# A change to a kernel

A Trainium2 kernel in raw Bass. Each change is traced through the code before it is run; then its result is given, and at the end why.

## The inputs

From the reference program:

~~~python
D_MODEL = 1024
BATCH = 1
SEQ = 256
DEPTH = 2
N_MEM = 256
N_MIXERS = 2
D_MIX = D_MODEL
XA_HEADS = 4
XA_HEAD_DIM = D_MODEL // 16
D_XA = XA_HEADS * XA_HEAD_DIM
D_TOK = D_MIX - D_XA
CONV_WIDTH = 3
ML_HEADS = 4
ML_HEAD_DIM = D_TOK // ML_HEADS
ML_CHUNK = 64
QK_CONV_WIDTH = 4
D_FF = 256 * int(math.ceil(8 * D_MODEL / 3 / 256))
LN_EPS = 1e-5
DEEPNORM_ALPHA = (2.0 * DEPTH) ** 0.25
DEEPNORM_BETA = (8.0 * DEPTH) ** -0.25
N_CONV_LAYERS = (DEPTH + 1) // 2
N_MLSTM_LAYERS = DEPTH // 2
D_IN_CONV = 3 * D_TOK + D_XA
D_IN_MLSTM = 4 * D_TOK + 2 * ML_HEADS + D_XA
DEPTH_2 = 1
CHUNK = 64
MAX_STREAM_CHUNKS = 64
POOL_WINDOWS = (2, 4, 8, 16)
POOL_GROUPS = len(POOL_WINDOWS)
D_POOL = D_MODEL // 2
POOL_GW = D_POOL // POOL_GROUPS
D_CONV = D_MODEL // 2
CONV_WIDTH_2 = 31
N_HEADS = 8
QK_NOPE = 64
QK_ROPE = 32
V_HEAD = 64
Q_LORA = 384
KV_LORA = 256
ROPE_THETA = 10000.0
Q_BLOCK = 128
N_BRANCH = 3
OFF_CONV = D_POOL
OFF_Q = OFF_CONV + 2 * D_CONV
N_EXPERTS = 16
def setup_inputs(seed=0):
    out = dict(first_inputs(seed))
    for name, value in second_inputs(seed + 1).items():
        if name != "x":
            out[name + "_2"] = value
    return out
def setup_inputs(seed=0):
    import zlib
    import numpy as np
    out = dict(_drawn_inputs(seed))
    spreads = {}
    factors = {'head_norm_g': 4.162,
     'b_gate_2': 2.727,
     'conv_b_2': 3.393,
     'conv_ln_g_2': 3.398,
     'conv_ln_b_2': 8.0,
     'q_norm_g_2': 8.0,
     'kv_norm_g_2': 4.369,
     'ln2_b_2': 2.796,
     'pool_scale_2': 5.841}
    for name, (base, spread) in spreads.items():
        noise = np.random.default_rng([zlib.crc32(name.encode()), seed]).standard_normal(out[name].shape)
        drawn = base * np.exp(spread * noise) if base else spread * noise
        out[name] = jnp.asarray(drawn.astype(out[name].dtype))
    for name, factor in factors.items():
        out[name] = (out[name] * factor).astype(out[name].dtype)
    return out
~~~

## The kernel

This version passes the check below. Parts that the changes do not touch are left out, as marked.

~~~python
import collections
import math
from contextlib import ExitStack
import numpy as np
import concourse.bass as bass
from concourse import mybir
from concourse.alu_op_type import AluOpType as ALU
D = 1024
T = 256
FF = 2816
NEXP = 16
NG = 4
# ... lines 13 to 20 left out
def weight_tiles():
    tiles = []
    def ffn(gate, up, down, gi, ui, di, chunks, up0, late=None):
# ... lines 24 to 33 left out
    def rows(name, idx, blocks, n0, n1, step=2):
        for k in range(0, blocks, step):
            tiles.append((name, idx, k, k + step, n0, n1))
# ... lines 37 to 54 left out
    tiles.append(("w_in_mlstm", (0,), 0, 8, 3072, 3080))
    tiles.append(("w_in_mlstm", (0,), 0, 8, 3080, 3336))
    rows("w_in_mlstm", (0,), 8, 1536, 2304)
    for j in range(3):
        for part in range(2):
            n = 768 * part + 256 * j
            tiles.append(("w_in_mlstm", (0,), 0, 8, n, n + 256))
    rows("w_in_mlstm", (0,), 8, 2304, 3072)
# ... lines 63 to 70 stand in the diff
            tiles.append(("w_in_2", (0,), 0, 8, n, n + 256))
    tiles.append(("w_uq_2", (0,), 0, 3, 0, 512))
    tiles.append(("w_uq_2", (0,), 0, 3, 512, 768))
    tiles.append(("w_ukv_2", (0,), 0, 2, 0, D))
    def gates(b):
        for j in range(4):
            n = 2208 + 1024 * b + 256 * j
            tiles.append(("w_in_2", (0,), 0, 8, n, n + 256))
# ... lines 79 to 91 left out
    for e in range(NEXP + 1):
        if e < NEXP:
            rows("exp_w_up_2", (0, e), 8, 0, D)
        if e:
            for n in range(2):
                tiles.append(("exp_w_down_2", (0, e - 1), 0, 4, 512 * n, 512 * n + 512))
    return tiles
def tile_width(t):
# ... lines 100 to 106 stand in the diff
    POFF[_n] = (_o, _o + _w)
    _o += _w
NPAR = _o
# ... lines 110 to 112 left out
AR = 10500
class Signal:
    def __init__(self, sem, step=1):
        self.sem, self.step, self.value, self.after, self.dry = sem, step, 0, {}, True
    def up(self, *events):
        self.value += self.step
        for event in events:
            self.after[event] = self.value
        return self.sem, self.step
    def at(self, *event):
        return self.sem, self.after.get(event, self.step) if self.dry else self.after[event]
    def now(self):
        return self.sem, max(self.value, self.step)
    def mark(self, *event):
        self.after[event] = self.value
    def knows(self, *event):
        return event in self.after
Pass = collections.namedtuple("Pass", "pe act dve whi_made wlo_made")
class Need:
    def __init__(self, e):
        self.e, self.met = e, {}
    def wait_ge(self, sem, value):
        if self.met.get(id(sem), 0) < value:
            self.e.wait_ge(sem, value)
            self.met[id(sem)] = value
# ... lines 138 to 144 left out
class Stream:
# ... lines 146 to 151 left out
    def tile(self, look=LOOK):
        self.upto(self.taken + look)
        self.taken += 1
    def ahead(self, look=LOOK):
        self.upto(self.taken + look - 1)
    def rows(self, ntile, hook={}, tail=False, opened=False):
        for group in row_groups(ntile, tail, opened):
            if not (opened and group[0] == 0):
                for i in range(len(group)):
                    self.tile(LOOK - i)
            for j in group:
                if j in hook:
                    hook[j]()
# ... lines 165 to 171 left out
def blocks(ap, n):
    return ap.rearrange("p (b n) -> p b n", n=n)
def flat3(z):
    return z.rearrange("p b n -> p (b n)")
# ... lines 176 to 179 left out
    def __init__(self, ar, at=0):
        self.ar, self.at = ar, at
    def take(self, n):
        self.at += n
        assert self.at <= AR, self.at
        return self.ar[:, self.at - n:self.at]
def program(nc, A, out):
# ... lines 187 to 190 left out
    with ctx:
        def sb(name, shape, dt=f32):
            return ctx.enter_context(nc.sbuf_tensor(name, shape, dt))
        def sem(name):
            return ctx.enter_context(nc.semaphore(name))
# ... lines 196 to 201 left out
        xhi, xlo = xs[:, 0, :, :], xs[:, 1, :, :]
        mhi = sb("mhi", [128, 8, T], f32r)
        mlo = sb("mlo", [128, 8, T], f32r)
# ... lines 205 to 208 left out
        par = sb("par", [128, NPAR])
# ... lines 210 to 219 left out
        cs = sb("cs", [128, 2, 2, 16])
        gsel = sb("gsel", [128, 2, T], f32r)
        tsel = sb("tsel", [128, 2, T], f32r)
        ar = sb("ar", [128, AR])
        bank_t = [ctx.enter_context(nc.psum_tensor(f"psw{i}", [128, 512], f32)) for i in range(4)]
        bank_t += [ctx.enter_context(nc.psum_tensor(f"psy{i}", [128, 512], f32)) for i in range(4)]
        def P(name, a=0, b=None):
            lo, hi = POFF[name]
            return par[:, lo + a:(hi if b is None else lo + b)]
        ident = P("ident")
        gbv = gb[:, :, :].rearrange("p a d -> p (a d)")
        pe, act, dve, pool = [Signal(sem(n)) for n in ("s_pe", "s_act", "s_dve", "s_pool")]
        whi_made, wlo_made = Signal(sem("s_whi")), Signal(sem("s_wlo"))
        pe2, act2, dve2 = [Signal(sem(n)) for n in ("o_pe", "o_act", "o_dve")]
        whi_made2, wlo_made2 = Signal(sem("o_whi")), Signal(sem("o_wlo"))
        main = Pass(pe, act, dve, whi_made, wlo_made)
        over = Pass(pe2, act2, dve2, whi_made2, wlo_made2)
        raw_in = [Signal(sem(f"s_raw{i}"), 16) for i in range(NR + 2)]
# ... lines 238 to 245 stand in the diff
            offs.append(offs[-1] + 128 * tile_width(t))
        main_tiles = len(tiles)
        expert0 = next(i for i, t in enumerate(tiles) if t[0] == "exp_w_up_2")
        offs = offs[:-1] + offs[expert0:-1]
        tiles = tiles + tiles[expert0:]
        more0 = next(i for i, t in enumerate(tiles) if t[0] == "w_router_2") + 5
# ... lines 252 to 255 left out
        place = {}
# ... lines 257 to 267 left out
        cosA = cs[:, 0, :, :]
        sinA = cs[:, 1, :, :]
# ... lines 270 to 276 left out
        arena = Arena(ar)
# ... lines 278 to 283 left out
        arena = Arena(ar)
# ... lines 285 to 305 left out
        gin = ar[:, 0:2 * D]
        arena = Arena(ar)
        va_s = ar[:, 0:1024].rearrange("p (t h n) -> p t h n", t=2, h=8)
        cq = arena.take(2 * 384).rearrange("p (t n) -> p t n", t=2)
        ck = arena.take(2 * 288).rearrange("p (t n) -> p t n", t=2)
        ss = arena.take(8)
        hfl = hf[:, :, :, :].rearrange("p a b n -> p (a b n)")
# ... lines 313 to 323 stand in the diff
        dwt = P("conv_dw").rearrange("p (b w) -> p b w", w=31)
        more = arena.take(2 * T)
# ... lines 326 to 331 stand in the diff
        G2 = [gb[:, s, 512 * h:512 * h + 512] for s in range(2) for h in range(2)]
        gate_t = (G0, G1, G2)
# ... lines 334 to 340 stand in the diff
        sq = zc[:, :, 0:256]
        pTr = kT[:, 0, :, :]
        pp = blocks(ar[:, 0:2 * D], D)
        arena = Arena(ar, 2 * D)
        pbc = arena.take(NG * T).rearrange("p (e n) -> p e n", e=NG)
        sel4 = arena.take(NG * 128)[0:NG].rearrange("p (e n) -> p e n", e=NG)
        earlier = arena.take(128)
# ... lines 348 to 390 left out
        def tensor(e):
# ... lines 392 to 394 left out
            def mm(o, l, rr, start, stop):
                return e.matmul(o, l, rr, start=start, stop=stop)
            def tr(o, i, n):
                return e.transpose(o, i, ident[0:n, 0:n])
            class Tile:
                def __init__(self, name, n0=None, made=wlo_made):
                    self.i = i = st["tile"]
                    t = tiles[i]
                    assert t[0] == name and (n0 is None or t[4] == n0), (t, name, n0)
                    st["tile"] += 1
                    self.kb, self.k0, self.n, self.made, self.cuts = t[3] - t[2], t[2], t[5] - t[4], made, part_cuts(t)
                    self.hi, self.lo = tile_views(i)
                def wait(self, k):
                    need.wait_ge(*self.made.at(self.i, sum(k >= c for c in self.cuts[1:])))
                def used(self):
                    return ("tile", self.i)
# ... lines 411 to 416 left out
            def bank(*key):
                st["bank"] += 1
                return claim((st["bank"] - 1) % 4, *key)
            def x_rows(n, t=None):
                def wait(k):
                    for t_ in range(2) if t is None else [t]:
                        need.wait_ge(*dve.at("xT", n, k // 4, t_))
                return wait
# ... lines 425 to 433 left out
            def pair(key, w, hi, lo, wait, m=128):
                b = bank(*key)
                for j in range(w.n // m):
                    ins = cols(b[0:m, 256 * j:256 * j + 256], w, m * j, m, hi, lo, wait)
                ins.then_inc(*pe.up(("bank", key), w.used()))
# ... lines 439 to 451 left out
            def rows_of(w, t, hi, lo, k0, mine, start, stop, wait, done=()):
                for i, outs in enumerate([[o] for o in mine] if stop else [mine]):
                    for k in range(w.kb):
                        w.wait(k)
                        wait(k0 + k)
                        lh, ll = hi[:, k0 + k, 128 * t:128 * t + 128], lo[:, k0 + k, 128 * t:128 * t + 128]
                        st_, en = start and k == 0, stop and k == w.kb - 1
                        for o, c0, c1 in outs:
                            mm(o, lh, w.hi[:, k, c0:c1], st_, False)
                        for o, c0, c1 in outs:
                            mm(o, lh, w.lo[:, k, c0:c1], False, False)
                        for o, c0, c1 in outs:
                            ins = mm(o, ll, w.hi[:, k, c0:c1], False, en)
                    if i < len(done):
                        ins.then_inc(*pe.up(*done[i]))
            def big_rows(tag, name, ntile, hi, lo, wait, splits=((0, 512), (512, 1024)), n0=None, hook={}, tail=False, opened=None):
# ... lines 468 to 470 left out
                for group in row_groups(ntile, tail, opened):
                    begun = opened and group[0] == 0
                    ws = opened["w"] if begun else [Tile(name, n0) for _ in group]
                    for t in range(1 if begun else 0, 2):
                        for j, w in zip(group, ws):
                            stop = j == ntile - 1
                            done = [[("y", tag, t, i)] for i in range(2)] if stop else [[]]
# ... lines 478 to 484 left out
            def open_half(f, ws, t, wait):
                b = bank("open", f, t)
                for i, w in enumerate(ws):
                    done = ([("bank", ("open", f, t))] if i else []) + ([w.used()] if t else [])
# ... lines 489 to 497 left out
            def ffn(f, n, opened=None):
# ... lines 499 to 521 left out
                ws = [Tile("ffn_w_down"), Tile("ffn_w_down")]
# ... lines 523 to 585 left out
            def mlstm_mixer():
# ... lines 587 to 604 left out
                def attend(h):
                    rows = [(192 * h, 192 * h + 128), (192 * h + 128, 192 * h + 192)] if h % 2 == 0 else [
# ... lines 607 to 673 left out
            open_half(3, opened, 0, x_rows(5, 0))
# ... lines 675 to 678 left out
            latents = {"w": [Tile("w_in_2"), Tile("w_in_2")], "y": [claim(4 + j, "y", "latent", j) for j in range(2)]}
            for j, w in enumerate(latents["w"]):
                rows_of(w, 0, xhi, xlo, w.k0, [(latents["y"][i][:, 0:c1 - c0], c0, c1) for i, (c0, c1) in enumerate(latent)], j == 0, False,
# ... lines 682 to 689 stand in the diff
                    need.wait_ge(*dve.at("lat", 1, i))
# ... lines 691 to 699 stand in the diff
                for t in range(2):
                    rows_of(w, t, mhi[:, 4:7, :], mlo[:, 4:7, :], 0, [(y[2 * t + i][:, 0:wdt], 0, wdt)], True, True,
                            lambda k: need.wait_ge(*dve.at("latT", 1, 1)), [[("uq", i), w.used()]] if t else ())
            y = [bank("y", "ukv", j) for j in range(4)]
            w = Tile("w_ukv_2")
            for t in range(2):
                rows_of(w, t, hhi[:, 0, :, :], hlo[:, 0, :, :], 0, [(y[2 * t + i][:, :], 512 * i, 512 * i + 512) for i in range(2)], True, True,
                        lambda k: need.wait_ge(*dve.at("latT", 1, 1)), [[("y", "ukv", t, 0)], [("y", "ukv", t, 1)] + ([w.used()] if t else [])])
            gate = {"n": 0}
            def gate_half():
                n, j, f = gate["n"] // 8, gate["n"] // 2 % 4, gate["n"] % 2
                gate["n"] += 1
                if f == 0:
                    gate["w"] = Tile("w_in_2", 2208 + 1024 * n + 256 * j)
                w, b = gate["w"], bank("gate", n, j, f)
                ins = cols(b[:, 0:256], w, 128 * f, 128, xhi, xlo, x_rows(6))
                ins.then_inc(*pe.up(("bank", ("gate", n, j, f)), *([w.used()] if f else [])))
            def project(name, hi, lo, wait, banks):
                for j in range(2):
                    w = Tile(name, 512 * j)
                    for f in range(4):
# ... lines 721 to 742 stand in the diff
                ins.then_inc(*pe.up(("bank", ("qkT", h))))
            def scores(h):
# ... lines 745 to 750 left out
            def turn_p(h):
# ... lines 752 to 755 left out
                ins.then_inc(*pe.up(("bank", ("pT", h))))
            def values(h):
# ... lines 758 to 762 left out
                need.wait_ge(*act.at("pT", h))
# ... lines 764 to 798 left out
            project("mla_proj_2", mhi[:, 0:4, :], mlo[:, 0:4, :], lambda k: need.wait_ge(*dve.at("headsT", 1)),
                    [claim(4 + j, "y", "mla", j) for j in range(4)])
            project("conv_proj_2", mhi[:, 4:8, :], mlo[:, 4:8, :], lambda k: need.wait_ge(*dve.at("convT")),
# ... lines 802 to 947 left out
        def scalar(e):
            need = Need(e)
            def took(key):
                return ("empty", key)
            def copy(o, i, **k):
                return e.activation(o, i, ACT.Copy, **k)
# ... lines 954 to 963 left out
            def from_bank(key, o, i, *events, **k):
                need.wait_ge(*pe.at("bank", key))
                copy(o, i(place[key]), **k).then_inc(*act.up(took(key), *events))
            def flat(b):
# ... lines 968 to 1058 left out
            def mlstm_mixer():
# ... lines 1060 to 1068 left out
                def weights(h):
# ... lines 1070 to 1073 left out
                    e.activation(wt[:, h, 256:384], b[:, 128:256], ACT.Exp, bias=ac[:, 1, h:h + 1],
                                 scale=-1.0).then_inc(*act.up(("decay", h), took(("decay", h))))
# ... lines 1076 to 1092 left out
                def states(h):
                    b = place["states", h]
                    need.wait_ge(*dve.at("den", h))
                    for t in range(2):
                        copy(hb[:, t, h, :], b[:, 256 * t:256 * t + 192],
                             scale=den[:, 1, h, t:t + 1]).then_inc(*act.up(("hb", h, t), *([took(("states", h))] if t else [])))
# ... lines 1099 to 1128 left out
            def rotary():
# ... lines 1130 to 1132 left out
                e.activation(cosA, cw[:, 3, :, :], ACT.Sin).then_inc(*act.up(("cs",)))
            need.wait_ge(*xT_in.at("xT"))
            copy(xhi[:, 0:4, :], xTr[:, 0:4, :]).then_inc(*act.up(("xhi", 0, 0, 0), ("xhi", 0, 0, 1)))
            w.upto(0)
            need.wait_ge(*xT2_in.at("xT"))
            copy(xhi[:, 4:8, :], xTr[:, 4:8, :]).then_inc(*act.up(("xhi", 0, 1, 0), ("xhi", 0, 1, 1)))
# ... lines 1139 to 1176 left out
            w.rows(4, opened=True)
            for t in range(2):
                need.wait_ge(*pe.at("y", "latent", t, 1))
                for i, wdt in ((0, 384), (1, 256)):
                    if t or i:
# ... lines 1182 to 1190 stand in the diff
                    copy(mhi[:, 4 + k, :] if i == 0 else hhi[:, 0, k, :], place["latentT", i, k][:, 0:256],
                         scale=P(g, k, k + 1)).then_inc(*act.up(("lathi", i, k)))
            for j in range(2):
                w.tile()
                w.tile()
                need.wait_ge(*pe.at("bank", ("glu", 1, j)))
# ... lines 1197 to 1202 stand in the diff
                for t in range(2):
                    o = qf[:, t, :, :].rearrange("p h n -> p (h n)")[:, 512 * i:512 * i + wdt]
                    copy(o, place["y", "uq", 2 * t + i][:, 0:wdt]).then_inc(*act.up(("qf", i, t), took(("y", "uq", 2 * t + i))))
            w.rows(1)
            for t in range(2):
                need.wait_ge(*pe.at("y", "ukv", t, 1))
                for i in range(2):
# ... lines 1210 to 1215 stand in the diff
                gate["n"] += 1
                if f == 0:
                    w.tile()
                blk = 8 * n + 2 * j + f
                need.wait_ge(*pe.at("bank", ("gate", n, j, f)))
                e.activation(gate_t[n][j][:, 256 * f:256 * f + 256], place["gate", n, j, f][:, 0:256], ACT.Identity if n else ACT.Sigmoid,
                             bias=P("b_gate", blk, blk + 1)).then_inc(*act.up(("gate", n, j), took(("gate", n, j, f))))
            def gate_sigmoid(n, j):
# ... lines 1224 to 1242 stand in the diff
                for t, (c0, c1) in enumerate(halves):
                    ins = e.activation(S[h % 3][:, c0:c1], S[h % 3][:, c0:c1], ACT.Exp, bias=mx_s[:, 2 * h + t:2 * h + t + 1],
# ... lines 1245 to 1259 left out
            for q in range(2):
                need.wait_ge(*pe.at("bank", ("headsT", q)))
                copy(mhi[:, 2 * q:2 * q + 2, :], blocks(place["headsT", q][:, :], 256)).then_inc(*act.up(("headshi", q)))
            gate_half()
            need.wait_ge(*dve.at("normed"))
            for k in range(4):
                e.activation(ca[:, k, :], ca[:, k, :], ACT.Silu, bias=P("conv_lb", k, k + 1),
                             scale=P("conv_g", k, k + 1)).then_inc(*act.up(("ca", k)))
# ... lines 1268 to 1271 left out
            copy(mhi[:, 4:8, :], ca).then_inc(*act.up(("convhi",)))
# ... lines 1273 to 1276 left out
            for i in range(2):
                w.tile()
                for j in (2 * i, 2 * i + 1):
                    need.wait_ge(*dve.at("sum", j))
                    copy(mhi[:, 2 * j:2 * j + 2, :], mgb[:, 2 * j:2 * j + 2, :]).then_inc(*act.up(("mergedhi", j)))
            need.wait_ge(*p_in.at("pT"))
            copy(hhi[:, 0, :, :], pTr).then_inc(*act.up(("pThi",)))
# ... lines 1284 to 1295 left out
            for t in range(2):
                need.wait_ge(*dve.at("x", 7, t, 1))
                copy((mhi, mlo)[0][:, :, :].rearrange("p b n -> p (b n)")[:, D * t:D * t + D], x[:, t, :]).then_inc(*act.up(("tokhi", t)))
            need.wait_ge(*pool.at("sel4"))
            copy(s_of, sel4).then_inc(*act.up(("s_of",)))
# ... lines 1301 to 1318 left out
                def up(ex):
                    for _ in range(4):
                        w.tile()
                    need.wait_ge(*s.pe.at("up", ex))
                    if ex > 1:
                        need.wait_ge(*s.dve.at("hT", ex - 2))
                    e.activation(flat3(hf[:, ex % 2, :, :]), place["egate", v, ex][:, :],
                                 ACT.Silu).then_inc(*s.act.up(("silu", ex), took(("egate", v, ex))))
                    w.ahead()
# ... lines 1328 to 1334 left out
                def take(c, n):
                    need.wait_ge(*s.pe.at("edown", 4 * c + 3, n))
                    if n and c == NG - 1:
                        need.wait_ge(*s.pe.at("edown", NEXP - 2, 1))
                    elif n:
                        need.wait_ge(*s.pe.at("back", c, 0, 1))
                    elif c:
                        need.wait_ge(*s.pe.at("back", c - 1, 1, 1))
                    copy(y_of(c, n)[0], place["ey", v, c, n][:, :]).then_inc(*s.act.up(("yhi", c, n)))
# ... lines 1344 to 1385 left out
        def vector(e):
            need = Need(e)
            def took(key):
                return ("empty", key)
# ... lines 1390 to 1399 left out
            def rest(lo, src, hi, event, scale=None):
                need.wait_ge(*act.at(*event))
                if scale is None:
                    return e.tensor_tensor(lo, src, hi.bitcast(f32), ALU.subtract)
                return e.scalar_tensor_tensor(out=lo, in0=src, scalar=scale, in1=hi.bitcast(f32), op0=ALU.mult, op1=ALU.subtract)
            def then(ins, *events):
                ins.then_inc(*dve.up(*events))
                need.wait_ge(*dve.now())
# ... lines 1408 to 1431 left out
                        then(e.tensor_tensor(corr[j], corr[j], place["up", f, c, j][:, 0:256], ALU.add), took(("up", f, c, j)))
# ... lines 1433 to 1511 left out
            def rotary():
# ... lines 1513 to 1517 left out
                    ins = e.tensor_scalar(ang[:, t, :], P("invf"), posf[:, t:t + 1], None, ALU.mult)
# ... lines 1519 to 1525 left out
                src = ang
                for c in (C1, C2, C3):
                    then(e.scalar_tensor_tensor(out=rr, in0=kk, scalar=-c, in1=src, op0=ALU.mult, op1=ALU.add))
                    src = rr
# ... lines 1530 to 1538 left out
            def scale(l):
# ... lines 1540 to 1591 left out
                        ins = e.tensor_scalar(gs[:, i, :], b[0:4, 256 * i:256 * i + 256], P("b_gates", i, i + 1)[0:4], None, ALU.add)
# ... lines 1593 to 1712 left out
            need.wait_ge(*act.at("cs"))
# ... lines 1714 to 1722 left out
                then(e.tensor_tensor(kr[:, t, 16:32], tmp[:, 2, 0:16], tmp[:, 3, 0:16], ALU.add), ("kr", t))
            for j in range(2):
                w.tile()
            for i, nb, g in ((0, 3, "q_g"), (1, 2, "kv_g")):
                for k in range(nb):
                    hi, lo = (mhi[:, 4 + k, :], mlo[:, 4 + k, :]) if i == 0 else (hhi[:, 0, k, :], hlo[:, 0, k, :])
                    rest(lo, place["latentT", i, k][:, 0:256], hi, ("lathi", i, k),
                         P(g, k, k + 1)).then_inc(*dve.up(("latT", i, k), took(("latentT", i, k))))
# ... lines 1731 to 1742 left out
            for j in range(2):
# ... lines 1744 to 1747 left out
                need.wait_ge(*pool.at("zc"))
                e.tensor_tensor(zc[:, 2 * j:2 * j + 2, 30:286], blocks(sg, 256), blocks(place["glu", 0, j][:, :], 256),
# ... lines 1750 to 1760 stand in the diff
                    w.tile()
                gate["n"] += 1
# ... lines 1763 to 1771 stand in the diff
            conv_some(4)
            for i in range(2):
# ... lines 1774 to 1777 left out
                    e.tensor_tensor(G0[j], G0[j], place["y", "pool", j][:, :], ALU.mult).then_inc(*dve.up(("m0", j), took(("y", "pool", j))))
                    conv_some(3)
# ... lines 1780 to 1787 stand in the diff
                    ins = e.tensor_reduce(mx_s[:, 2 * h + t:2 * h + t + 1], S[i][:, c0:c1], X, ALU.max, negate=True)
                ins.then_inc(*dve.up(("mx_s", h)))
            for step in range(12):
                if 0 <= step - 1 < 8:
                    scores(step - 1)
                gate_half()
# ... lines 1794 to 1804 left out
            e.tensor_tensor(ca, ca, place["mean",][:, 0:256].unsqueeze(1).to_broadcast([128, 4, 256]),
                            ALU.subtract).then_inc(*dve.up(("centred",), took(("mean",))))
# ... lines 1807 to 1823 left out
            rest(mlo[:, 4:8, :], ca, mhi[:, 4:8, :], ("convhi",)).then_inc(*dve.up(("convT",)))
# ... lines 1825 to 1840 left out
            rest(hlo[:, 0, :, :], pTr, hhi[:, 0, :, :], ("pThi",)).then_inc(*dve.up(("pT",)))
# ... lines 1842 to 1894 left out
            def experts(v, s):
# ... lines 1896 to 1915 left out
                def up(ex):
                    for _ in range(4):
                        w.tile()
                    hs = flat3(hf[:, ex % 2, :, :])
                    need.wait_ge(*s.act.at("silu", ex))
                    need.wait_ge(*s.dve.at("wsl", ex // 8))
                    e.scalar_tensor_tensor(out=hs, in0=place["eup", v, ex][:, :], scalar=wsl[:, ex:ex + 1], in1=hs, op0=ALU.mult,
                                           op1=ALU.mult).then_inc(*s.dve.up(("h", ex), took(("eup", v, ex))))
                    w.ahead()
                def turn_h(ex):
                    hi, lo = hT_of(ex)
# ... lines 1927 to 1929 left out
                def take(c, n):
                    hi, lo = y_of(c, n)
                    need.wait_ge(*s.act.at("yhi", c, n))
                    e.tensor_tensor(lo, place["ey", v, c, n][:, :], hi.bitcast(f32),
                                    ALU.subtract).then_inc(*s.dve.up(("ysplit", c, n), took(("ey", v, c, n))))
                    if n == 0:
                        need.wait_ge(*act.at("pbc", c // 2))
                        placed()
                        if c > 1:
                            need.wait_ge(*s.pe.at("back", c - 2, 1, 1))
                        e.tensor_scalar(tsel[:, c % 2, :], pbc[:, c, :], col[:, 0:1], None, ALU.is_equal).then_inc(*s.dve.up(("T", c)))
# ... lines 1941 to 2010 left out
        def gpsimd(e):
            need = Need(e)
            def then(ins, *events):
                ins.then_inc(*pool.up(*events))
                need.wait_ge(*pool.now())
            def load_gb(n, k):
                e.dma_start(gbv, A["ln"][k:k + 1, :].broadcast_to((128, 2 * D))).then_inc(*gb_in.up(("gb", n)))
# ... lines 2018 to 2044 left out
            e.dma_start(hn, A["rows"][:, 24:792].broadcast_to((128, 768))).then_inc(*hn_in.up(("hn",)))
# ... lines 2046 to 2071 left out
            load_gb(5, 5)
            for t in range(2):
# ... lines 2074 to 2079 stand in the diff
            rstd_of(6, 1)
# ... lines 2081 to 2118 stand in the diff
            e.dma_start(pTr, blocks(A["pT"][:, :], T)).then_inc(*p_in.up(("pT",)))
            for j in range(4):
# ... lines 2121 to 2160 left out
        def sync(e):
            need = Need(e)
            def load(i, c0=0, c1=None, landed=None):
                w = tile_width(tiles[i])
                src = A["ws"][offs[i]:offs[i] + 128 * w].rearrange("(p c) -> p c", c=w)
# ... lines 2166 to 2171 left out
                e.dma_start(raw_t[slot[i]][:, c0:c1], src[:, c0:c1]).then_inc(*(landed or raw_in[slot[i]]).up(("raw", i)))
# ... lines 2173 to 2211 left out
            for t in range(2):
                for h in range(2):
                    need.wait_ge(*dve.at("x", 8, t, h))
                    e.dma_start(half_of(ov, t, h), half_of(x, t, h)).then_inc(*out_in.up(("out", t, h)))
            need.wait_ge(*out_in.at("out", 1, 1))
        for engine in (tensor, scalar, vector, gpsimd, sync):
# ... lines 2218 to 2220 left out
        with nc.Block() as block:
            @block.sync
            def _(e):
                sync(e)
            @block.scalar
            def _(e):
                scalar(e)
            @block.vector
            def _(e):
                vector(e)
            @block.gpsimd
            def _(e):
                gpsimd(e)
            @block.tensor
            def _(e):
# ... lines 2236 to 2241 left out
def token_major_T(a):
    tok, f = a.shape
    return np.ascontiguousarray(a.T.reshape(f // 128, 128, tok).transpose(1, 0, 2).reshape(128, -1))
def lay_out(inputs):
    a = {k: np.asarray(v) for k, v in inputs.items()}
    parts = []
    for name, idx, k0, k1, n0, n1 in weight_tiles():
# ... lines 2249 to 2251 left out
    ws = np.concatenate(parts)
    par = np.zeros((128, NPAR), np.float32)
    def put(name, v):
        lo, hi = POFF[name]
        par[:v.shape[0], lo:hi] = v.reshape(v.shape[0], -1)
# ... lines 2257 to 2263 left out
    put("pool_scale", feature_major(a["pool_scale_2"][0]))
    put("q_g", feature_major(a["q_norm_g_2"][0]))
    put("kv_g", feature_major(a["kv_norm_g_2"][0]))
    put("pool_w", np.ascontiguousarray(a["pool_w_2"][0].transpose(1, 0, 2)))
    put("ident", np.eye(128, dtype=np.float32))
    mask = np.zeros((128, 384), np.float32)
    mask[0:64, 64:128] = -1e30
# ... lines 2271 to 2287 stand in the diff
    from concourse.bass_utils import run_bass_kernel_spmd as _run
    nc = _bacc.Bacc("TRN2", target_bir_lowering=False, num_devices=1)
    arrays, aps = {}, {}
    for name, a in lay_out(inputs).items():
        a = np.ascontiguousarray(a)
# ... lines 2293 to 2298 left out
~~~

## The check

Each version is built for the chip and then run in the instruction-level simulator with its race detector on. The run must end, and the outputs must be finite and agree with the reference within bounds. A version can fail by a data race, a semaphore race, a deadlock, NaN or inf, wrong values, a read of memory that it has not written, or a refusal by the build. The simulator fills memory that was never written with NaN and refuses most reads of bytes that still belong to an earlier tile.

## Change 1, to the kernel above

~~~diff
--- before.py
+++ after.py
@@ -63,8 +63,7 @@
     mixed(1)
     first_ffn(1, 1)
     rows("w_in_2", (0,), 8, 1536, 2208)
-    for j in range(2):
-        tiles.append(("w_in_2", (0,), 0, 8, 256 * j, 256 * j + 256))
+    rows("w_in_2", (0,), 8, 0, 512, 4)
     for j in range(2):
         for part in range(2):
             n = 512 + 512 * part + 256 * j
@@ -100,7 +99,7 @@
     return (t[3] - t[2]) * (t[5] - t[4])
 PARAMS = [("conv_w", 18), ("qkconv", 48), ("conv_dw", 124), ("conv_b", 4), ("conv_g", 4), ("conv_lb", 4),
           ("b_gate", 24), ("pool_scale", 4), ("q_g", 3), ("kv_g", 2), ("pool_w", 512),
-          ("ident", 128), ("mask", 384), ("cnt", 64), ("invf", 16), ("b_gates", 2)]
+          ("ident", 128), ("mask", 384), ("invf", 16), ("b_gates", 2)]
 POFF = {}
 _o = 0
 for _n, _w in PARAMS:
@@ -238,8 +237,9 @@
         half_in, par_in, brow_in, pos_in, x_in, xT_in, xT2_in, mem_in, p_in, gb_in, gbin_in, hn_in, out_in = [
             Signal(sem(n), 16) for n in ("s_half", "s_par", "s_brow", "s_pos", "s_x", "s_xT", "s_xT2", "s_mem", "s_p", "s_gb",
                                          "s_gbin", "s_hn", "s_out")]
+        means_in = Signal(sem("s_means"), 16)
         every = [pe, act, dve, pool, whi_made, wlo_made, pe2, act2, dve2, whi_made2, wlo_made2, *raw_in, half_in, par_in,
-                 brow_in, pos_in, x_in, xT_in, xT2_in, mem_in, p_in, gb_in, gbin_in, hn_in, out_in]
+                 brow_in, pos_in, x_in, xT_in, xT2_in, mem_in, p_in, gb_in, gbin_in, hn_in, out_in, means_in]
         tiles = weight_tiles()
         offs = [0]
         for t in tiles:
@@ -313,11 +313,11 @@
         junk = hfl[:, 512:896]
         tmp = arena.take(4 * 128).rearrange("p (s n) -> p s n", s=4)
         kr = arena.take(2 * 32).rearrange("p (t n) -> p t n", t=2)
-        up_ = arena.take(4 * 272).rearrange("p (b n) -> p b n", b=4)
-        up_wsum = ar[:, arena.at - 4 * 272:arena.at + 4 * 272]
-        wsum = arena.take(4 * 272).rearrange("p (b n) -> p b n", b=4)
-        wt2 = arena.take(4 * 272).rearrange("p (b n) -> p b n", b=4)
-        pooled = [wt2[:, g, :] if g % 2 == 0 else wsum[:, g, :] for g in range(4)]
+        up_wsum = arena.take(2048)
+        up_ = blocks(up_wsum[:, 0:1024], 512)
+        pooled = blocks(up_wsum[:, 1024:2048], 256)
+        wt2 = arena.take(1024)
+        roped = wt2.rearrange("p (s t h n) -> p s t h n", s=4, t=2, h=8)
         zc = arena.take(4 * 286).rearrange("p (b n) -> p b n", b=4)
         ca = kT[:, :, :, :].rearrange("p a b n -> p (a b) n")
         sg = hfl[:, 0:512]
@@ -326,6 +326,7 @@
         qf = arena.take(2 * 768).rearrange("p (t h n) -> p t h n", t=2, h=8)
         kf = r[:, :, 0:768].rearrange("p t (h n) -> p t h n", h=8)
         mg = arena.take(8 * T)
+        means = mg[:, 0:4 * 384].rearrange("p (g n) -> p g n", g=4)
         mgb = mg.rearrange("p (b n) -> p b n", b=8)
         G0 = [mg[:, 512 * j:512 * j + 512] for j in range(4)]
         G1 = [flat3(z[:, s, :, :]) for z in (vm, hf) for s in range(2)]
@@ -334,7 +335,7 @@
         qkT = [r[0:96, :, 768:1024], blocks(up_wsum[0:96, 1536:2048], 256)]
         S = [up_wsum[:, 0:384], up_wsum[:, 384:768], tmp.rearrange("p s n -> p (s n)")[:, 0:384]]
         pTb = [up_wsum[:, 768 + 384 * i:1152 + 384 * i] for i in range(2)]
-        ob_s = flat3(wt2)[:, 0:1024].rearrange("p (t n) -> p t n", t=2)
+        ob_s = wt2.rearrange("p (t n) -> p t n", t=2)
         mx_s, sm_s, ri_s = arena.take(16), arena.take(16), arena.take(16)
         halves = ((0, 128), (128, 384))
         ones, dg, vc = more[:, 0:128], more[:, 128:384], more[:, 384:388]
@@ -682,8 +683,12 @@
                         x_rows(6, 0))
             turned(6, 1)
             big_rows("latent", "w_in_2", 4, xhi, xlo, lambda j, k: x_rows(6)(k), latent, opened=latents)
+            rows_p = [bank("pool", t) for t in range(2)]
             for j in range(2):
-                pair(("pool", j), Tile("w_in_2", 256 * j), xhi, xlo, x_rows(6))
+                w = Tile("w_in_2", 0)
+                for t in range(2):
+                    done = ([("bank", ("pool", t))] if j else []) + ([w.used()] if t else [])
+                    rows_of(w, t, xhi, xlo, w.k0, [(rows_p[t][:, :], 0, 512)], j == 0, j == 1, x_rows(6), [done] if done else ())
             for i, o, nb in ((0, cq, 3), (1, ck, 2)):
                 for k in range(nb):
                     b = bank("latentT", i, k)
@@ -691,9 +696,28 @@
                     for t in range(2):
                         ins = tr(b[:, 128 * t:128 * t + 128], o[:, t, 128 * k:128 * k + 128], 128)
                     ins.then_inc(*pe.up(("bank", ("latentT", i, k))))
+            def pool_means():
+                for i in range(2):
+                    b = bank("pooled", i)
+                    need.wait_ge(*act.at("up", 1))
+                    need.wait_ge(*means_in.at("means"))
+                    for f in range(2):
+                        g, c = 2 * i + f, 256 * f
+                        mm(b[:, c:c + 256], up_[:, 0, 128 * g:128 * g + 128], means[:, g, 0:256], True, False)
+                        ins = mm(b[:, c + 128:c + 256], up_[:, 1, 128 * g:128 * g + 128], means[:, g, 256:384], False, True)
+                    ins.then_inc(*pe.up(("bank", ("pooled", i))))
+            def pool_groups():
+                for i in range(2):
+                    b = bank("poolw", i)
+                    need.wait_ge(*act.at("pooled", i))
+                    for f in range(2):
+                        g = 2 * i + f
+                        ins = mm(b[:, 256 * f:256 * f + 256], P("pool_w", 128 * g, 128 * g + 128), pooled[:, g, :], True, True)
+                    ins.then_inc(*pe.up(("bank", ("poolw", i))))
             for j in range(2):
                 pair(("glu", 0, j), Tile("w_in_2", 512 + 256 * j), xhi, xlo, x_rows(6))
                 pair(("glu", 1, j), Tile("w_in_2", 1024 + 256 * j), xhi, xlo, x_rows(6))
+                (pool_means, pool_groups)[j]()
             y = [claim(4 + j, "y", "uq", j) for j in range(4)]
             for i, wdt in ((0, 512), (1, 256)):
                 w = Tile("w_uq_2", 512 * i)
@@ -721,22 +745,14 @@
                         blk = 4 * j + f
                         ins = cols(banks[blk // 2][:, 256 * (blk % 2):256 * (blk % 2) + 256], w, 128 * f, 128, hi, lo, wait)
                     ins.then_inc(*pe.up(("projected", name, j), w.used()))
-            for _ in range(4):
-                gate_half()
-            for g in range(4):
-                b = bank("poolw", g)
-                need.wait_ge(*pool.at("pooled", g))
-                ins = mm(b[:, 0:256], P("pool_w", 128 * g, 128 * g + 128), pooled[g][:, 16:272], True, True)
-                ins.then_inc(*pe.up(("bank", ("poolw", g))))
-            for _ in range(4):
+            for _ in range(8):
                 gate_half()
             project("pool_proj_2", mhi[:, 0:4, :], mlo[:, 0:4, :], lambda k: need.wait_ge(*dve.at("poolT", 3)),
                     [claim(4 + j, "y", "pool", j) for j in range(4)])
             def turn_qk(h):
                 b = bank("qkT", h)
-                need.wait_ge(*pool.at("rope", 1))
+                need.wait_ge(*dve.at("rope"))
                 need.wait_ge(*act.at("kf", 1))
-                need.wait_ge(*pool.at("kr", 1))
                 for n, src in enumerate((qf, kf)):
                     for t in range(2):
                         ins = tr(b[0:96, 256 * n + 128 * t:256 * n + 128 * t + 128], src[:, t, h, :], 128)
@@ -1182,9 +1198,10 @@
                         need.wait_ge(*act.at("squares", t if i else 0, 0 if i else 1))
                     e.activation(junk[:, 0:wdt], place["y", "latent", 2 * t + i][:, 0:wdt], ACT.Square,
                                  accum_out=ss[:, 2 * t + i:2 * t + i + 1]).then_inc(*act.up(("squares", t, i)))
-            for j in range(2):
-                w.tile()
-                from_bank(("pool", j), up_[:, 2 * j:2 * j + 2, 16:272], lambda b: blocks(b[:, :], 256), ("up", j))
+            w.tile()
+            w.tile()
+            for t in range(2):
+                from_bank(("pool", t), up_[:, t, :], flat, ("up", t))
             for i, nb, g in ((0, 3, "q_g"), (1, 2, "kv_g")):
                 for k in range(nb):
                     need.wait_ge(*pe.at("bank", ("latentT", i, k)))
@@ -1197,6 +1214,15 @@
                 if j:
                     need.wait_ge(*dve.at("zc", 0))
                 e.activation(sg, place["glu", 1, j][:, :], ACT.Sigmoid).then_inc(*act.up(("sg", j), took(("glu", 1, j))))
+                for i in range(2):
+                    if j == 0:
+                        from_bank(("pooled", i), pooled[:, 2 * i:2 * i + 2, :], lambda b: blocks(b[:, :], 256), ("pooled", i))
+                    else:
+                        need.wait_ge(*pe.at("bank", ("poolw", i)))
+                        for f in range(2):
+                            g = 2 * i + f
+                            copy(mhi[:, g, :], place["poolw", i][:, 256 * f:256 * f + 256],
+                                 scale=P("pool_scale", g, g + 1)).then_inc(*act.up(("poolhi", g)))
             for i, wdt in ((0, 512), (1, 256)):
                 w.tile()
                 need.wait_ge(*pe.at("uq", i))
@@ -1210,6 +1236,8 @@
                     yv = place["y", "ukv", 2 * t + i][:, :].rearrange("p (h n) -> p h n", h=4)
                     copy(kf[:, t, 4 * i:4 * i + 4, 0:64], yv[:, :, 0:64])
                     copy(va_s[:, t, 4 * i:4 * i + 4, :], yv[:, :, 64:128]).then_inc(*act.up(("kf", t), took(("y", "ukv", 2 * t + i))))
+                need.wait_ge(*dve.at("kr", t))
+                copy(kf[:, t, :, 64:96], kr[:, t, :].unsqueeze(1).to_broadcast([128, 8, 32])).then_inc(*act.up(("kf", t)))
             gate = {"n": 0}
             def gate_half():
                 n, j, f = gate["n"] // 8, gate["n"] // 2 % 4, gate["n"] % 2
@@ -1224,19 +1252,14 @@
                 o = gate_t[n][j]
                 need.wait_ge(*act.at("gate", n, j))
                 e.activation(o, o, ACT.Sigmoid).then_inc(*act.up(("gates", n, j)))
-            for _ in range(4):
-                gate_half()
-            for g in range(4):
-                need.wait_ge(*pe.at("bank", ("poolw", g)))
-                copy(mhi[:, g, :], place["poolw", g][:, 0:256], scale=P("pool_scale", g, g + 1)).then_inc(*act.up(("poolhi", g)))
-            for _ in range(4):
+            for _ in range(8):
                 gate_half()
             for _ in range(2):
                 w.tile()
             def turn_qk(h):
                 if h > 1:
                     need.wait_ge(*pe.at("bank", ("scores", h - 2)))
-                need.wait_ge(*pe.at("bank", ("poolw", 3)))
+                need.wait_ge(*pe.at("bank", ("poolw", 1)))
                 from_bank(("qkT", h), qkT[h % 2], lambda b: blocks(b[0:96, :], 256), ("qkT", h))
             def scores(h):
                 need.wait_ge(*dve.at("mx_s", h))
@@ -1750,11 +1773,23 @@
                                 ALU.mult).then_inc(*dve.up(("zc", j), took(("glu", 0, j))))
                 if j == 0:
                     conv_some(12)
+            for g in range(4):
+                rest(mlo[:, g, :], place["poolw", g // 2][:, 256 * (g % 2):256 * (g % 2) + 256], mhi[:, g, :], ("poolhi", g),
+                     P("pool_scale", g, g + 1)).then_inc(*dve.up(("poolT", g), *([took(("poolw", g // 2))] if g % 2 else [])))
             for i in range(2):
                 w.tile()
                 conv_some(6)
             w.rows(1)
             conv_some(6)
+            need.wait_ge(*act.at("qf", 1, 1))
+            x1, x2 = qf[:, :, :, 64:80], qf[:, :, :, 80:96]
+            cb_ = cosA.unsqueeze(2).to_broadcast([128, 2, 8, 16])
+            sb_ = sinA.unsqueeze(2).to_broadcast([128, 2, 8, 16])
+            for i, (a, c) in enumerate(((x1, cb_), (x2, sb_), (x2, cb_), (x1, sb_))):
+                ins = e.tensor_tensor(roped[:, i, :, :, :], a, c, ALU.mult)
+            then(ins)
+            e.tensor_tensor(x1, roped[:, 0, :, :, :], roped[:, 1, :, :, :], ALU.subtract)
+            e.tensor_tensor(x2, roped[:, 2, :, :, :], roped[:, 3, :, :, :], ALU.add).then_inc(*dve.up(("rope",)))
             gate = {"n": 0}
             def gate_half():
                 if gate["n"] % 2 == 0:
@@ -1763,9 +1798,6 @@
             for _ in range(4):
                 gate_half()
                 conv_some(5)
-            for g in range(4):
-                rest(mlo[:, g, :], place["poolw", g][:, 0:256], mhi[:, g, :], ("poolhi", g),
-                     P("pool_scale", g, g + 1)).then_inc(*dve.up(("poolT", g), took(("poolw", g))))
             for _ in range(4):
                 gate_half()
                 conv_some(4)
@@ -1780,8 +1812,7 @@
             def scores(h):
                 i = h % 3
                 need.wait_ge(*pe.at("bank", ("scores", h)))
-                need.wait_ge(*pe.at("bank", ("pT", h - 3) if h > 2 else ("poolw", 3)))
-                need.wait_ge(*pool.at("rope", 1))
+                need.wait_ge(*pe.at("bank", ("pT", h - 3) if h > 2 else ("poolw", 1)))
                 then(e.scalar_tensor_tensor(out=S[i], in0=place["scores", h][:, 0:384], scalar=96.0 ** -0.5, in1=P("mask"), op0=ALU.mult,
                                             op1=ALU.add), took(("scores", h)))
                 for t, (c0, c1) in enumerate(halves):
@@ -2074,6 +2105,7 @@
                 need.wait_ge(*dve.at("xT", 5, 0, t))
                 need.wait_ge(*dve.at("xT", 5, 1, t))
             e.dma_start(gin, A["ln"][6:7, :].broadcast_to((128, 2 * D))).then_inc(*gbin_in.up(("gin",)))
+            e.dma_start(means, A["means"][:, :].rearrange("p (g n) -> p g n", g=4)).then_inc(*means_in.up(("means",)))
             rstd_of(5.5, 0)
             rstd_of(6, 0)
             rstd_of(5.5, 1)
@@ -2081,38 +2113,8 @@
             need.wait_ge(*dve.at("ms"))
             e.tensor_tensor(ss[:, 4:8], ss[:, 0:4], mhalf[:, 0:4], ALU.pow).then_inc(*pool.up(("rms",)))
             normed(6)
-            then(e.memset(up_[:, :, 0:16], 0.0))
-            need.wait_ge(*act.at("up", 1))
-            for g in range(4):
-                src, lo = up_[:, g, :], 0
-                bufs = [wsum[:, g, :], wt2[:, g, :]]
-                for s in range(g + 1):
-                    step, dst = 1 << s, bufs[s % 2]
-                    lo += step
-                    then(e.tensor_tensor(dst[:, lo:272], src[:, lo:272], src[:, lo - step:272 - step], ALU.add))
-                    src = dst
-                o = pooled[g]
-                then(e.tensor_tensor(o[:, 16:32], src[:, 16:32], P("cnt", 16 * g, 16 * g + 16), ALU.mult))
-                then(e.tensor_scalar(o[:, 32:272], src[:, 32:272], 1.0 / (2 << g), None, ALU.mult))
-                e.tensor_tensor(o[:, 16:272], o[:, 16:272], up_[:, g, 16:272], ALU.subtract).then_inc(*pool.up(("pooled", g)))
             e.memset(zc[:, :, 0:30], 0.0).then_inc(*pool.up(("zc",)))
             e.memset(ones, 1.0 / 512).then_inc(*pool.up(("ones",)))
-            need.wait_ge(*act.at("qf", 1, 1))
-            need.wait_ge(*act.at("cs"))
-            need.wait_ge(*dve.at("kr", 1))
-            for t in range(2):
-                x1, x2 = qf[:, t, :, 64:80], qf[:, t, :, 80:96]
-                tv = [tmp[:, s, :].rearrange("p (h n) -> p h n", h=8) for s in range(4)]
-                cb_ = cosA[:, t, :].unsqueeze(1).to_broadcast([128, 8, 16])
-                sb_ = sinA[:, t, :].unsqueeze(1).to_broadcast([128, 8, 16])
-                for o, a, c in ((tv[0], x1, cb_), (tv[1], x2, sb_), (tv[2], x2, cb_), (tv[3], x1, sb_)):
-                    ins = e.tensor_tensor(o, a, c, ALU.mult)
-                then(ins)
-                then(e.tensor_tensor(x1, tv[0], tv[1], ALU.subtract))
-                then(e.tensor_tensor(x2, tv[2], tv[3], ALU.add), ("rope", t))
-            for t in range(2):
-                need.wait_ge(*pe.at("y", "ukv", 1, 1))
-                e.tensor_copy(kf[:, t, :, 64:96], kr[:, t, :].unsqueeze(1).to_broadcast([128, 8, 32])).then_inc(*pool.up(("kr", t)))
             need.wait_ge(*dve.at("vc"))
             e.tensor_tensor(vc[:, 2:4], vc[:, 0:2], mhalf[:, 0:2], ALU.pow).then_inc(*pool.up(("vc",)))
             need.wait_ge(*dve.at("convT"))
@@ -2271,17 +2273,19 @@
     mask[0:64, 128 + 192:384] = -1e30
     put("mask", mask)
     put("b_gates", a["b_gates"][0].reshape(2, 4).T)
-    cnt = np.zeros((128, 4, 16), np.float32)
-    for g in range(4):
-        cnt[:, g, :] = 1.0 / np.minimum(np.arange(16) + 1, 2 << g)
-    put("cnt", cnt)
     invf = np.power(np.float32(10000.0), -np.arange(0, 32, 2, dtype=np.float32) / np.float32(32))
     put("invf", np.tile(invf.astype(np.float32), (128, 1)))
     g = [a["ln_g"][l, j] for l in range(2) for j in range(3)] + [a["ln_in_g_2"], a["ln1_g_2"][0], a["ln2_g_2"][0]]
     b = [a["ln_b"][l, j] for l in range(2) for j in range(3)] + [a["ln_in_b_2"], a["ln1_b_2"][0], a["ln2_b_2"][0]]
     ln = np.stack([np.concatenate([p, q]) for p, q in zip(g, b)])
     rows = np.concatenate([a["b_gates"][0], a["router_bias_2"], a["head_norm_g"][0].reshape(-1)])[None, :]
-    return {"ws": ws, "par": par, "ln": ln, "rows": np.ascontiguousarray(rows), "x": a["x"], "xT": token_major_T(a["x"][0]),
+    means = np.zeros((4, 256, 256), np.float32)
+    for g in range(4):
+        for t in range(256):
+            means[g, max(0, t + 1 - (2 << g)):t + 1, t] = np.float32(1) / np.float32(min(t + 1, 2 << g))
+            means[g, t, t] -= 1
+    means = np.concatenate([means[:, 0:128], means[:, 128:, 128:]], axis=2).transpose(1, 0, 2).reshape(128, -1)
+    return {"ws": ws, "par": par, "means": np.ascontiguousarray(means), "ln": ln, "rows": np.ascontiguousarray(rows), "x": a["x"], "xT": token_major_T(a["x"][0]),
             "memT": token_major_T(a["mem"][0]), "pT": token_major_T(a["p_2"][0, 0]), "pos": a["positions_2"].reshape(2, 128).T}
 def kernel(**inputs):
     import concourse.bacc as _bacc
~~~

### Trace

1. Hunks in diff order.
- `weight_tiles`: the two pool tiles of `w_in_2` become two K halves, 4 blocks by 512 columns.
- `PARAMS`: `cnt` is dropped.
- A new signal `means_in` is added, also to `every`.
- Arena: `up_wsum` (2048), `up_`, `pooled`, `wt2` (1024) and `roped` replace three 1088-column buffers. `means` lies in `mg[:, 0:1536]`. `ob_s` follows `wt2`.
- tensor: row-major pool projection in two banks, `pool_means`, `pool_groups`, eight gate halves together, and new waits in `turn_qk`.
- scalar: copies to `up_`, `pooled`, `mhi[:, g]`, and the `kr` broadcast into `kf`.
- vector: the `mlo` remainders move earlier, and the rotary products are added.
- gpsimd: a `means` DMA is added. Pooling, rotary and the `kf` copy go.
- `lay_out`: the `means` array is built.

2. Tiles. `rows("w_in_2", (0,), 8, 0, 512, 4)` gives (0,4) and (4,8), each 4*512 = 2048 wide, equal to 8*256. `Tile("w_in_2", 0)` asserts `t[4] == n0`, and both start at 0. Tile count and later indices stay.

3. Pool projection. For j=0, t=0, `done` is [], so `()` is passed and there is no increment. For j=0, t=1 the tile is released. For j=1, t=0 bank ("pool", 0) is signalled; for j=1, t=1 bank ("pool", 1) and the tile. `start` is true only for j=0 and k=0, and `stop` only at the last k of j=1. Do the interleaved groups clear each other's bits? They sit in two different banks, and the Trainium skill's PSUM page confines clearing to one bank. Each output is 512 fp32 wide, exactly one bank. Closed.

4. Banks. From pool0 = slot a: pool1 a+1, latentT a+2, a+3, a, a+1, a+2, glu00 a+3, glu10 a, pooled0 a+1, pooled1 a+2, glu01 a+3, glu11 a, poolw0 a+1, poolw1 a+2, then ukv a+3, a, a+1, a+2. glu01 needs vector's `zc` 0, which needs `sg` 0 and pool `zc`. poolw0 needs pooled0 emptied, which scalar does at the end of j=0. ukv2 needs `took(("poolw", 0))` from vector's `rest` at g=1, which needs `poolhi` 1, which needs PE's poolw0. No arrow points forward to PE work behind the waiter, so no cycle appears. The lines of `claim` are left out.

5. `pool_means`. The stationary operand is `up_[:, 0, 128*g:...]`, tokens by features, and the moving one `means[:, g, 0:256]`, source token by target token. The second matmul adds tokens 128 to 255 to targets 128 to 255 only. In `lay_out` the array has shapes (4,128,256) and (4,128,128), joined to (4,128,384) and then transposed to (128, 1536). Targets below 128 have no source above 127, so the omitted corner is zero.
 For g=0, t=0 the weight is 1, minus 1 = 0; the removed code gave x*1 - x. For g=3, t=200 sources 185 to 200 get 1/16, and the diagonal loses 1. The values agree.

6. Does the first matmul, with stop False and a partial second one, leave columns unfinished? The PSUM page says `last_mm` has no observable effect. The first write sets bits on 256 columns, so the second adds on c+128 to c+256. The next f has start True and clears the bank's bits but not data, and f=0 no longer accumulates. Values hold.

7. `means` storage. Offsets: cq 768, ck to 1344, ss 1352, tmp 1864, kr 1928, `up_wsum` 3976, `wt2` 5000, `zc` 6144, `more` 6656, `qf` 8192, `mg` 10240, three 16s to 10288, below 10500 and 192 lower than before. The DMA is issued after `dve.at("xT", 5, ...)` for both halves, so the mixer's readers lie behind it. Whether the FFN then running keeps data in columns 8192 to 9728 is in left-out lines. Readers wait `means_in.at("means")`; one DMA adds 16. The overwrite by `G0` follows PE's gate bank, which PE issues after `pool_means`, and matmuls complete in order. Closed for what is printed.

8. Reuse of `up_wsum`. S[0], S[1] cover 0:768 over `up_`. Vector waits `("poolw", 1)`, behind both `pool_means` on PE. qkT[1] at 1536:2048 lies over `pooled`; scalar waits the same event. S[2] is `tmp`, now touched only by vector's own `kr` work, whose last write goes through `then`. The dropped wait on pool `rope` is matched by the removal of pool's use of `tmp`. `ob_s` over `roped` is written only after scores, which come after `dve.at("rope")`.

9. Rotary on vector. `need.wait_ge(*act.at("cs"))` precedes it in the same program, and `act.at("qf", 1, 1)` is waited. `roped[:, i]` is [128,2,8,16], 4*256 = 1024 columns. The cosine operand has steps 16, 0, 1, three free dimensions, which the three 3-D patterns of `s3s3d3_tt` hold. Products are followed by `then(ins)`, so the dependent adds wait. x1's write carries no increment but is followed by x2's; the engine is strict FIFO. PE waits `dve.at("rope")`.
 Does waiting for `qf` block vector for ever? PE's uq needs `latT` and the uq tiles, both made earlier by vector. Closed.

10. `kf`. Scalar waits `dve.at("kr", t)`, then writes columns 64:96 and marks ("kf", t) again. `up` overwrites the event with the later value, so PE's `act.at("kf", 1)` covers all of it. `kr` is computed before vector's tile work, so no cycle.

11. Pool scaling. `mhi[:, 0:4]` and `mlo[:, 0:4]` are written earlier. uq reads only `mhi[:, 4:7]`, and earlier mixer reads on PE precede poolw. `poolT` 3 still gates the projection, and attention overwrites these blocks later.
 Two groups now share a bank. Scalar signals `poolhi` 0 and then reads columns 256:512 of poolw0 while vector may read columns 0:256 for `rest`. The PSUM page says two engines reading one bank and quadrant at once raise `PSUM_COLLISION`. Nothing orders these two reads: vector waits only `("poolhi", g)`. As memory accesses they are read against read and disjoint, so no data hazard exists. Whether the check's simulator reports read against read cannot be derived from the printed lines. This one stays open.

12. Removed gpsimd waits. `zc` and `ones` memsets still follow `normed(6)`. The later `vc` and `convT` waits stay. No printed line still waits `pool` for "pooled", "rope" or "kr".

13. Weighing. The matrices, banks and orderings close. The riskiest new access is the shared poolw bank. Its contents are ordered by `need.wait_ge(*pe.at("bank", ("poolw", i)))` and `("poolhi", g)`, and only the simultaneous reads remain possible as a bank conflict. Second is the early `means` DMA, closed by the `xT` 5 waits as far as printed. The forecast is a pass, with a bank conflict as the main alternative.

Verdict before the run: it passes the check (chance of passing: 70 in 100).

### Result

The version failed with a data race.

~~~text
PsumBankConflict: PSUM bank conflict (core 0): DVE READ(psw2) and the earlier Activation READ(psw2) both use PSUM bank 2, partitions 0-31, and nothing orders them: the earlier instruction is Activation instruction #859 and engine DVE is only synchronized with Activation instructions through #858.
Prior Instruction I-2458 : ACT Activation out=[dt.float32r@mhi_set+256:[[2048, 128], [1, 256]]] in=[dt.float32@psw2_set+256:[[512, 128], [1, 256]], 0, dt.float32@par_set+227:[[1277, 128], [1, 1]], 0] func=ActivationFunctionType.Copy  update:S[s_act]++1
Current Instruction I-5953 : DVE TensorScalarPtr wait:S[s_act]>=482 out=[dt.float32r@mlo_set:[[2048, 128], [1, 256]]] in=[dt.float32@psw2_set:[[512, 128], [1, 256]], dt.float32@par_set+226:[[1277, 128], [1, 1]], dt.float32@mhi_set:[[2048, 128], [1, 256]]] op0=AluOpType.mult reverse0=False op1=AluOpType.subtract reverse1=False apply_transpose=False is_tensor_scalar_addr=False is_scalar_tensor_tensor=True is_tensor_tensor_scan=False negate_second_output=False  update:S[s_dve]++1
~~~

## Trying a fix

Step 11 found this. Activation #859 is scalar's g=1 copy from psw2 columns 256:512; DVE's g=0 `rest` reads 0:256 after S[s_act]>=482, which covers only #858, `("poolhi", 0)`. Vector must wait for the bank's second copy, for both banks: g=2 has the same slip.

~~~diff
--- before.py
+++ after.py
@@ -1775,5 +1775,5 @@
                     conv_some(12)
             for g in range(4):
-                rest(mlo[:, g, :], place["poolw", g // 2][:, 256 * (g % 2):256 * (g % 2) + 256], mhi[:, g, :], ("poolhi", g),
+                rest(mlo[:, g, :], place["poolw", g // 2][:, 256 * (g % 2):256 * (g % 2) + 256], mhi[:, g, :], ("poolhi", 2 * (g // 2) + 1),
                      P("pool_scale", g, g + 1)).then_inc(*dve.up(("poolT", g), *([took(("poolw", g // 2))] if g % 2 else [])))
             for i in range(2):
~~~

Vector now waits for `poolhi` 1 before g=0 and 1, and for `poolhi` 3 before g=2 and 3, so scalar has left each bank first. Scalar's copies need only PE's `poolw` events, so no cycle arises and no count changes. The remaining risk is a later fault that the stop hid, in the rotary products, the `kf` broadcast or the reuse of `up_wsum`; those orderings close as printed. Chance of passing: 77 in 100.

The patched version passed the check.

The pass confirms the cure for both banks: vector's first read of each now follows scalar's last (not run on a chip). It gives up the overlap of vector's even groups with scalar's odd copies. Four banks, one per group as before the change, would be another mend, untested. "Scalar's copies need only PE's `poolw` events" is false: in scalar's stream they also follow `need.wait_ge(*dve.at("zc", 0))`, which vector signals earlier, so no cycle arises.

## Why change 1 failed

The rule that decides the case stands in the Trainium skill's PSUM page: two different engines may not access one bank and quadrant at once, reads against reads and disjoint columns included. Before the change each group had its own `bank("poolw", g)`, and vector's wait for `("poolhi", g)` came after scalar's one read of that bank.

A chip would be harmed when the reads overlap: the page measures `PSUM_COLLISION` and wrong data for ScalarE-read with VectorE-read (this kernel on a chip: not run).

The trace in hindsight. Step 11 found the exact pair of reads, cited the page's collision rule and left the point open, but it played the hazard down with a false sentence: "As memory accesses they are read against read and disjoint, so no data hazard exists." The same page says that colliding reads mostly return wrong data, at disjoint columns of the bank too. The question of what the simulator reports was left open; the check's list of failures does not name a PSUM bank conflict, and the result shows that it is counted as a data race.

Step 13's "The matrices, banks and orderings close." is false for the two `poolw` banks. The step then said of the bank's contents that they are ordered and forecast a pass, although no line closed the simultaneous reads that it had just named. An open access that the page forbids should have outweighed the orderings that closed.

Step 4 holds: it gives poolw0 the slot a+1, which fits `psw2` with a = 1. The arena sums of step 7 recount correctly. The patched version passed with one event changed, so the run showed no second fault behind the first.

To carry over. When a change packs two groups that used separate PSUM banks into one bank, check that every two accesses by different engines to the same bank and quadrant are ordered one way or the other, reads and disjoint columns included. A wait for the other engine's access to the same columns does not order its later accesses to the rest of the bank.
